# A change to a kernel

A Trainium2 kernel in raw Bass. Each change is traced through the code before it is run; then its result is given, and at the end why.

## The inputs

From the reference program:

~~~python
D_MODEL = 1024
BATCH = 1
SEQ = 256
DEPTH = 2
DEC_BATCH = 8
DEC_SEQ = 4
PAST_LEN = 2048
PAGE_SIZE = 128
D_A = D_MODEL // 2
D_B = D_MODEL // 2
CONV_A_WIDTH = 31
CONV_B_WIDTH = 3
POOL_WINDOWS = (2, 4, 8, 16)
N_POOL_GROUPS = len(POOL_WINDOWS)
POOL_GROUP = D_MODEL // N_POOL_GROUPS
POOL_HIST = max(POOL_WINDOWS) - 1
D_FF = 256 * ((8 * D_MODEL // 3 + 255) // 256)
N_EVEN = (DEPTH + 1) // 2
N_ODD = DEPTH // 2
EPS = 1e-6
kernel_name = "hybrid_conv_pool_macaron_decode_step"
_drawn_inputs = setup_inputs
def setup_inputs(seed: int = 0) -> dict:
    key = jax.random.key(seed)
    ks = jax.random.split(key, 24)
    f32 = jnp.float32
    nrm = lambda k, shape, s: jax.random.normal(k, shape, f32) * s
    return {
        "x_prompt": nrm(ks[0], (BATCH, SEQ, D_MODEL), 1.0),
        "x_sample": nrm(ks[1], (DEC_BATCH, DEC_SEQ, D_MODEL), 1.0),
        "state_conv_a": nrm(ks[2], (N_EVEN, DEC_BATCH, CONV_A_WIDTH - 1, D_A), 0.5),
        "state_conv_b": nrm(ks[3], (N_EVEN, DEC_BATCH, CONV_B_WIDTH - 1, D_B), 0.5),
        "state_pool": nrm(ks[4], (N_ODD, DEC_BATCH, POOL_HIST, D_MODEL), 1.0),
        "norm_g": 1.0 + nrm(ks[5], (DEPTH, 3, D_MODEL), 0.02),
        "ffn_w_in": nrm(ks[6], (DEPTH, 2, D_MODEL, 2 * D_FF), D_MODEL ** -0.5),
        "ffn_w_out": nrm(ks[7], (DEPTH, 2, D_FF, D_MODEL), D_FF ** -0.5),
        "mix_w_in": nrm(ks[8], (N_EVEN, D_MODEL, 2 * D_A + 3 * D_B), D_MODEL ** -0.5),
        "conv_a_w": nrm(ks[9], (N_EVEN, CONV_A_WIDTH, D_A), CONV_A_WIDTH ** -0.5),
        "conv_a_b": nrm(ks[10], (N_EVEN, D_A), 0.02),
        "ln_a_g": 1.0 + nrm(ks[11], (N_EVEN, D_A), 0.02),
        "ln_a_b": nrm(ks[12], (N_EVEN, D_A), 0.02),
        "conv_b_w": nrm(ks[13], (N_EVEN, CONV_B_WIDTH, D_B), CONV_B_WIDTH ** -0.5),
        "mix_w_out": nrm(ks[14], (N_EVEN, D_A + D_B, D_MODEL), (D_A + D_B) ** -0.5),
        "pool_w": nrm(ks[15], (N_ODD, N_POOL_GROUPS, POOL_GROUP, POOL_GROUP), POOL_GROUP ** -0.5),
        "pool_b": nrm(ks[16], (N_ODD, D_MODEL), 0.02),
        "pool_scale": 0.5 + nrm(ks[17], (N_ODD, D_MODEL), 0.05),
        "final_norm_g": 1.0 + nrm(ks[18], (D_MODEL,), 0.02),
    }
def setup_inputs(seed=0):
    import zlib
    import numpy as np
    out = dict(_drawn_inputs(seed))
    spreads = {}
    factors = {'conv_a_b': 3.808, 'ln_a_g': 6.301, 'ln_a_b': 8.0, 'pool_b': 7.922, 'final_norm_g': 2.905}
    for name, (base, spread) in spreads.items():
        noise = np.random.default_rng([zlib.crc32(name.encode()), seed]).standard_normal(out[name].shape)
        drawn = base * np.exp(spread * noise) if base else spread * noise
        out[name] = __import__('jax').numpy.asarray(drawn.astype(out[name].dtype))
    for name, factor in factors.items():
        out[name] = (out[name] * factor).astype(out[name].dtype)
    return out
~~~

## The kernel

This version passes the check below. Parts that the changes do not touch are left out, as marked.

~~~python
from contextlib import ExitStack
import concourse.bass as bass
from concourse import mybir
F32 = mybir.dt.float32
F32R = mybir.dt.float32r
ALU = mybir.AluOpType
ACT = mybir.ActivationFunctionType
P = 128
PROMPT, SEQS, STEP = 256, 8, 4
T = PROMPT + SEQS * STEP
D = 1024
KD = D // P
DFF = 2816
KF = DFF // P
DA = 512
KA = DA // P
TAPS_A, TAPS_B = 31, 3
HA, HB, HC = TAPS_A - 1, TAPS_B - 1, 15
WINDOWS = (2, 4, 8, 16)
EPS = 1e-6
RING, SLOT = 4, 2048
UNITS = KF // 2
IN_CHUNKS = 2 * UNITS
QUARTERS = 4
Q_SPLIT = ((0, 6), (6, 12), (12, 18), (18, 22))
OUT_CHUNKS = QUARTERS * len(Q_SPLIT)
FFN_CHUNKS = IN_CHUNKS + OUT_CHUNKS
A_UNITS = 10
A_CHUNKS = A_UNITS + 4
FFN_BASE = (0, FFN_CHUNKS + A_CHUNKS, 2 * FFN_CHUNKS + A_CHUNKS, 3 * FFN_CHUNKS + A_CHUNKS + 1)
A_BASE = FFN_CHUNKS
C_BASE = 3 * FFN_CHUNKS + A_CHUNKS
CHUNKS = C_BASE + 1 + FFN_CHUNKS
SPLIT_NORMS = (0, 1, 2, 3, 4, 5)
DIRECT_NORMS = (0, 1, 2, 3, 4, 5)
FFN_NORM = (0, 2, 3, 5)
NEXT_NORM = (1, 3, 4, 6)
FIRST_IN = 3 * (((0, 0), (1, 0), (0, 1), (1, 1)),) + (((0, 0), (0, 1), (1, 0), (1, 1)),)
SUM_STEPS = KD - 1
R_BANK = 2
A_OUT_BANK = (3, 0, 1, 2, 4, 5, 6, 7)
C_BANK = (0, 1, 2, 3, 5, 6, 7, 4)
PC_G, PC_WA, PC_BA, PC_LG, PC_LB, PC_WB, PC_PB, PC_PS = 0, 56, 180, 184, 188, 192, 204, 212
PARAMS = 220
def sum_bank(n):
    return 3 if n > 0 else 5
def stat_bank(n):
    return 4 if n != 5 else 7
def out_bank(m):
    return 4 + m % 4
def build(nc, a):
    ctx = ExitStack()
    with ctx:
        def sb(name, shape, dt=F32):
            return ctx.enter_context(nc.sbuf_tensor(name, shape, dt))
        def sem(name):
            return ctx.enter_context(nc.semaphore(name))
        w_raw = sb("w_raw", [P, RING, SLOT])
        w_hi = sb("w_hi", [P, RING, SLOT], F32R)
        w_lo = sb("w_lo", [P, RING, SLOT], F32R)
        x = sb("x", [P, KD, T])
        x_hi = sb("x_hi", [P, KD, T], F32R)
        x_lo = sb("x_lo", [P, KD, T], F32R)
        h_hi = sb("h_hi", [P, KF, T], F32R)
        h_lo = sb("h_lo", [P, KF, T], F32R)
        gate_buf = sb("gate_buf", [P, 4, T])
        scaled, acted = gate_buf[:, 0:2, :], gate_buf[:, 2:4, :]
        norm_buf = sb("norm_buf", [P, 4, T])
        squares, rms, square_sum = norm_buf[:, 0:2, :], norm_buf[:, 2, :], norm_buf[:, 3, :]
        r = sb("r", [P, T])
        ones = sb("ones", [P, P])
        ident = sb("ident", [P, P])
        taps_hi = sb("taps_hi", [P, TAPS_A], F32R)
        taps_lo = sb("taps_lo", [P, TAPS_A])
        eps = sb("eps", [P, 1])
        primed = sb("primed", [P, 1])
        par = sb("par_sb", [P, PARAMS])
        bias_scaled = sb("bias_scaled", [P, KD])
        count_i = sb("count_i", [P, HC], mybir.dt.int32)
        inv_count = sb("inv_count", [P, len(WINDOWS), HC])
        head = sb("head", [P, 2, HC])
        mix = sb("mix", [P, 5760])
        psum = ctx.enter_context(nc.psum_tensor("psum", [P, 8, 512], F32))
        ea_w, eb_w = HA + PROMPT + SEQS * (HA + STEP), HB + PROMPT + SEQS * (HB + STEP)
        ext_a = mix[:, 0:KA * ea_w].rearrange("p (i n) -> p i n", i=KA)
        eb0 = KA * ea_w
        ext_b = mix[:, eb0:eb0 + KA * eb_w].rearrange("p (i n) -> p i n", i=KA)
        y0 = eb0 + KA * eb_w
        y_a = mix[:, y0:y0 + KA * T].rearrange("p (i n) -> p i n", i=KA)
        y_b = mix[:, y0 + KA * T:y0 + 2 * KA * T].rearrange("p (i n) -> p i n", i=KA)
        ln_sq = y_b
        inverse_std = square_sum
        row_hi, row_lo = (h[:, 0:2, :].rearrange("p a b -> p (a b)")[:, 0:HA + PROMPT] for h in (h_hi, h_lo))
        diag_hi, diag_lo = (
            h[:, KD:KF, :].rearrange("p a b -> p (a b)")[:, 0:TAPS_A * P].rearrange("p (k n) -> p k n", k=TAPS_A)
            for h in (h_hi, h_lo))
        n_prod = SEQS * STEP * TAPS_A
        tap_prod = norm_buf[:, :, :].rearrange("p a b -> p (a b)")[:, 0:n_prod].rearrange(
            "p (s t k) -> p s t k", s=SEQS, t=STEP)
        n_hist = SEQS * HC
        n_tail = HC + SEQS * STEP
        ec_w = HC + PROMPT + SEQS * (HC + STEP)
        taken = [0]
        def of_mix(tiles, n):
            taken[0] += tiles * n
            return mix[:, taken[0] - tiles * n:taken[0]].rearrange("p (i n) -> p i n", i=tiles)
        state_c = of_mix(KD, SEQS * (HC + STEP)).rearrange("p i (s n) -> p (i s) n", s=SEQS)
        prompt_tail = of_mix(KD, HC)
        xg_tail = of_mix(KD, n_tail)
        y_out = mix[:, taken[0]:taken[0] + KD * T].rearrange("p (i n) -> p i n", i=KD)
        ext_c = of_mix(KD, ec_w)
        c_squares = of_mix(2, T)
        c_square = [c_squares[:, m % 2, :] for m in range(4)] + [norm_buf[:, m, :] for m in range(4)]
        win = [buf[:, :, :].rearrange("p a b -> p (a b)")[:, 0:2 * ec_w].rearrange("p (i n) -> p i n", i=2)
               for buf in (gate_buf, norm_buf)]
        ext_pair = [ext_c[:, 2 * g:2 * g + 2, :] for g in range(4)]
        win_raw = w_raw[:, C_BASE % RING, 0:2 * ec_w].rearrange("p (i n) -> p i n", i=2)
        pool_win = {1: (win[1], win_raw), 3: (ext_pair[0], ext_pair[1], ext_pair[0], ext_pair[1])}
        def prompt_of(ext, i, hist, at, n=PROMPT):
            return ext[:, i, at:at + n]
        def sample_of(ext, i, hist, at, n=STEP):
            s = ext[:, i, hist + PROMPT:hist + PROMPT + SEQS * (hist + STEP)]
            return s.rearrange("p (s n) -> p s n", s=SEQS)[:, :, at:at + n]
        def bank(b, lo=0, hi=T):
            return psum[:, b, lo:hi]
        def sample_cols(ap):
            return ap.rearrange("p (s n) -> p s n", s=SEQS)
        def pcol(c):
            return par[:, c:c + 1]
        w_landed = [sem(f"w_landed{i}") for i in range(RING)]
        w_high = sem("w_high")
        w_low = sem("w_low")
        w_used = sem("w_used")
        w_first = sem("w_first")
        first_high = sem("first_high")
        first_low = sem("first_low")
        x_landed = [sem(f"x_landed{i}") for i in range(2)]
        par_landed = sem("par_landed")
        hist_ab_landed = sem("hist_ab_landed")
        hist_c_landed = sem("hist_c_landed")
        consts_set = sem("consts_set")
        pads_set = sem("pads_set")
        count_set = sem("count_set")
        x_new = sem("x_new")
        xg_ready = sem("xg_ready")
        x_high = sem("x_high")
        x_low = sem("x_low")
        squared = sem("squared")
        sum_step = sem("sum_step")
        stat_full = sem("stat_full")
        rms_ready = sem("rms_ready")
        r_ready = sem("r_ready")
        pair_full = sem("pair_full")
        gate_scaled = sem("gate_scaled")
        up_scaled = sem("up_scaled")
        gate_acted = sem("gate_acted")
        hid_ready = sem("hid_ready")
        hid_high = sem("hid_high")
        out_full = sem("out_full")
        hid_low = sem("hid_low")
        a_gate_scaled = sem("a_gate_scaled")
        a_gate_acted = sem("a_gate_acted")
        a_evacuated = sem("a_evacuated")
        conv_prompt = sem("conv_prompt")
        tap_products = sem("tap_products")
        taps_high = sem("taps_high")
        taps_low = sem("taps_low")
        diag_ready = sem("diag_ready")
        row_high = sem("row_high")
        row_low = sem("row_low")
        conv_pe_full = sem("conv_pe_full")
        conv_pe_ready = sem("conv_pe_ready")
        ident_zero = sem("ident_zero")
        ident_set = sem("ident_set")
        conv_sample_sum = sem("conv_sample_sum")
        conv_sample = sem("conv_sample")
        prime_done = sem("prime_done")
        y_ready = sem("y_ready")
        y_high = sem("y_high")
        y_low = sem("y_low")
        ln_sum_full = sem("ln_sum_full")
        ln_centred = sem("ln_centred")
        ln_squared = sem("ln_squared")
        ln_var_full = sem("ln_var_full")
        ln_std_ready = sem("ln_std_ready")
        ln_scaled = sem("ln_scaled")
        a_out_full = sem("a_out_full")
        a_state_out = sem("a_state_out")
        c_full = sem("c_full")
        c_hist_ready = sem("c_hist_ready")
        c_evacuated = sem("c_evacuated")
        window_step = sem("window_step")
        square_added = sem("square_added")
        tail_ready = sem("tail_ready")
        state_ready = sem("state_ready")
        c_state_out = sem("c_state_out")
        y_done = sem("y_done")
        out_stored = sem("out_stored")
        own = sem("own")
        block = ctx.enter_context(nc.Block())
        def x_low_count(n, tiles):
            return KD * SPLIT_NORMS.index(n) + tiles
        def x_new_count(n, tiles):
            return KD * (n - 1) + tiles
        def xg_count(n, tiles):
            return KD * (n - 1) + tiles
        @block.sync
        def _(sp):
            def slot_free(c, more=0):
                sp.wait_ge(w_low, c - RING + 1 + more)
                if c == C_BASE + RING:
                    sp.wait_ge(x_new, x_new_count(5, 4))
            def load(c, dst0, src0, dst1, src1):
                sp.dma_start(dst0, src0).then_inc(w_landed[c % RING], 16)
                sp.dma_start(dst1, src1).then_inc(w_landed[c % RING], 16)
            def load_in(f, c, half, unit):
                w = a["ffn_w_in"][f // 2, f % 2].rearrange("(k p) (g n) -> p k g n", p=P, g=2)
                dst = w_raw[:, c % RING, :].rearrange("p (k g n) -> p k g n", k=4, g=2)
                k = slice(4 * half, 4 * half + 4)
                cols = bass.ds(unit * 2 * P, 2 * P)
                load(c, dst[:, :, 0, :], w[:, k, 0, cols], dst[:, :, 1, :], w[:, k, 1, cols])
            def first_loads():
                w = a["ffn_w_in"][0, 0].rearrange("(k p) (g n) -> p k g n", p=P, g=2)
                dst = w_raw[:, 0, :].rearrange("p (k g n) -> p k g n", k=4, g=2)
                for half, landed in ((0, w_first), (1, w_landed[0])):
                    k = slice(2 * half, 2 * half + 2)
                    for g in range(2):
                        sp.dma_start(dst[:, k, g, :], w[:, k, g, 0:2 * P]).then_inc(landed, 16)
                    tiles = slice(4 * half, 4 * half + 4)
                    sp.dma_start(x[:, tiles, :], a["x_t"][:, tiles, :]).then_inc(x_landed[half], 16)
            def load_out(f, c, part, quarter):
                w = a["ffn_w_out"][f // 2, f % 2].rearrange("(k p) n -> p k n", p=P)
                k0, k1 = Q_SPLIT[part]
                km = (k0 + k1) // 2
                dst = w_raw[:, c % RING, 0:(k1 - k0) * 2 * P].rearrange("p (k n) -> p k n", n=2 * P)
                cols = bass.ds(quarter * 2 * P, 2 * P)
                load(c, dst[:, 0:km - k0, :], w[:, k0:km, cols], dst[:, km - k0:k1 - k0, :], w[:, km:k1, cols])
# ... lines 238 to 279 left out
            def mixer_c():
                slot_free(C_BASE)
                w = a["pool_w"][0].rearrange("g (k p) n -> p (g k) n", p=P)
                dst = w_raw[:, C_BASE % RING, :].rearrange("p (k n) -> p k n", k=KD)
                load(C_BASE, dst[:, 0:4, :], w[:, 0:4, :], dst[:, 4:8, :], w[:, 4:8, :])
            def history_ab():
                for i in range(KA):
                    sp.dma_start(sample_of(ext_a, i, HA, 0, HA), a["hist_a"][:, i, :, :]).then_inc(hist_ab_landed, 16)
                    sp.dma_start(sample_of(ext_b, i, HB, 0, HB), a["hist_b"][:, i, :, :]).then_inc(hist_ab_landed, 16)
            def mixer_a_state():
                sp.wait_ge(a_evacuated, 2 * KA)
                sp.wait_ge(hist_ab_landed, 16 * 2 * KA)
                for i in range(KA):
                    sp.dma_start(a["new_a_prompt"][:, i, :], ext_a[:, i, PROMPT:PROMPT + HA]).then_inc(a_state_out, 16)
                    sp.dma_start(a["new_a_sample"][:, i, :, :], sample_of(ext_a, i, HA, STEP, HA)).then_inc(a_state_out, 16)
                    sp.dma_start(a["new_b_prompt"][:, i, :], ext_b[:, i, PROMPT:PROMPT + HB]).then_inc(a_state_out, 16)
                    sp.dma_start(a["new_b_sample"][:, i, :, :], sample_of(ext_b, i, HB, STEP, HB)).then_inc(a_state_out, 16)
            def history_c():
                sp.wait_ge(a_state_out, 16 * 4 * KA)
                sp.wait_ge(y_low, KD)
                sp.dma_start(state_c[:, :, 0:HC], a["hist_c"].rearrange("p i s n -> p (i s) n")).then_inc(hist_c_landed, 16)
            def mixer_c_state():
                sp.wait_ge(state_ready, 2)
                sp.dma_start(a["new_c_prompt"], prompt_tail).then_inc(c_state_out, 16)
                sp.dma_start(a["new_c_sample"].rearrange("p i s n -> p (i s) n"),
                             state_c[:, :, STEP:HC + STEP]).then_inc(c_state_out, 16)
# ... lines 306 to 323 left out
            def low(c, n, more=0):
                pool.wait_ge(w_high, c + 1 + more)
                s = c % RING
                pool.tensor_tensor(w_lo[:, s, 0:n], w_raw[:, s, 0:n], w_hi[:, s, 0:n].bitcast(F32),
                                   ALU.subtract).then_inc(w_low, 1)
# ... lines 329 to 332 left out
            def first(c):
                for k in range(4):
                    if k < 3:
                        pool.wait_ge(first_high, 3 * c + k + 1)
                    else:
                        pool.wait_ge(w_high, c + 1)
                    cols = slice(k * 4 * P, (k + 1) * 4 * P)
                    pool.tensor_tensor(w_lo[:, c, cols], w_raw[:, c, cols], w_hi[:, c, cols].bitcast(F32),
                                       ALU.subtract).then_inc(first_low if k < 3 else w_low, 1)
# ... lines 342 to 377 left out
            def new_state_c():
                pool.wait_ge(tail_ready, KD)
                pool.wait_ge(r_ready, 5)
                pool.wait_ge(hist_c_landed, 16)
                tail_r = r[:, PROMPT - HC:PROMPT].unsqueeze(1).broadcast_to([P, KD, HC])
                pool.tensor_tensor(prompt_tail, xg_tail[:, :, 0:HC], tail_r, ALU.mult).then_inc(state_ready, 1)
                sample_r = sample_cols(r[:, PROMPT:T]).unsqueeze(1).broadcast_to([P, KD, SEQS, STEP])
                pool.tensor_tensor(state_c[:, :, HC:HC + STEP].rearrange("p (i s) n -> p i s n", s=SEQS),
                                   xg_tail[:, :, HC:n_tail].rearrange("p i (s n) -> p i s n", s=SEQS),
                                   sample_r, ALU.mult).then_inc(state_ready, 1)
            def tap_product(i):
                pool.wait_ge(a_evacuated, i + 1)
                if i == 0:
                    pool.wait_ge(par_landed, 16)
                    pool.wait_ge(hist_ab_landed, 16 * 2 * KA)
                else:
                    pool.wait_ge(conv_sample_sum, i)
                row = sample_of(ext_a, i, HA, 0)
                under = bass.AP(row.tensor, row.offset, [[5760, P], [HA + STEP, SEQS], [1, STEP], [1, TAPS_A]])
                taps = par[:, PC_WA + TAPS_A * i:PC_WA + TAPS_A * (i + 1)]
                taps = taps.unsqueeze(1).unsqueeze(1).broadcast_to([P, SEQS, STEP, TAPS_A])
                pool.tensor_tensor(tap_prod, under, taps, ALU.mult).then_inc(tap_products, 1)
# ... lines 400 to 416 left out
        def chunk_cols(c):
            for base in FFN_BASE:
                if base + IN_CHUNKS <= c < base + FFN_CHUNKS:
                    k0, k1 = Q_SPLIT[(c - base - IN_CHUNKS) % 4]
                    return (k1 - k0) * 2 * P
            return SLOT
        @block.scalar
        def _(act):
            def high(c, i=None):
                if c >= CHUNKS:
                    return
                more = 0 if i is None else i
                n = chunk_cols(c)
                act.wait_ge(w_landed[c % RING], 32 * (c // RING + 1) + 32 * more)
                if c >= RING:
                    act.wait_ge(w_used, c - RING + 1 + RING * more)
                act.activation(w_hi[:, c % RING, 0:n], w_raw[:, c % RING, 0:n], ACT.Copy).then_inc(w_high, 1)
            def high_part(n, m):
                if n == 0:
                    act.wait_ge(x_landed[m // 4], 16)
                else:
                    act.wait_ge(x_new, x_new_count(n, m + 1))
                if n in DIRECT_NORMS:
                    act.activation(x_hi[:, m, :], x[:, m, :], ACT.Copy,
                                   scale=pcol(PC_G + KD * n + m)).then_inc(x_high, 1)
                elif n in SPLIT_NORMS:
                    act.wait_ge(xg_ready, xg_count(n, m + 1))
                    b = A_OUT_BANK[m] if n == 2 else out_bank(m)
                    act.activation(x_hi[:, m, :], bank(b), ACT.Copy).then_inc(x_high, 1)
# ... lines 446 to 459 left out
            def norm_tile(n, m):
                high_part(n, m)
                square(n, m)
            def tail(m):
                act.activation(xg_tail[:, m, :], x[:, m, PROMPT - HC:T], ACT.Copy,
                               scale=pcol(PC_G + KD * 4 + m)).then_inc(tail_ready, 1)
            primes = [0]
            def prime(func):
                if primes[0]:
                    act.wait_ge(prime_done, primes[0])
                primes[0] += 1
                act.activation(primed[:, :], eps[:, :], func).then_inc(prime_done, 1)
            def root(n):
                act.wait_ge(stat_full, n + 1)
                act.activation(rms, bank(stat_bank(n)), ACT.Sqrt, bias=eps[:, :],
                               scale=1.0 / D).then_inc(rms_ready, 1)
            def hidden(f, b, z, j, pairs_before):
                act.wait_ge(gate_scaled, pairs_before + 1)
                act.activation(acted[:, z, :], scaled[:, z, :], ACT.Silu).then_inc(gate_acted, 1)
                act.wait_ge(hid_ready, pairs_before + 1)
                act.activation(h_hi[:, j, :], bank(b), ACT.Copy).then_inc(hid_high, 1)
            def hidden_at(f, p, i=None):
                b = 4 * (p // 2 % 2) + 2 * (p % 2)
                if i is None:
                    hidden(f, b, p % 2, p, KF * f + p)
                else:
                    hidden(f, b, p % 2, bass.ds(4 * i + p, 1), 4 * i + (KF * f + p))
# ... lines 487 to 524 left out
            def split_y(k, src):
                act.activation(h_hi[:, k, :], src, ACT.Copy).then_inc(y_high, 1)
# ... lines 527 to 603 left out
            def first(c, k):
                act.wait_ge(w_first if (c, k) in ((0, 0), (0, 1)) else w_landed[c], 32)
                cols = slice(k * 4 * P, (k + 1) * 4 * P)
                act.activation(w_hi[:, c, cols], w_raw[:, c, cols], ACT.Copy).then_inc(first_high if k < 3 else w_high, 1)
# ... lines 608 to 629 left out
            def product(b, s, col, hi, lo, k, first, last):
                w_h, w_l = w_hi[:, s, col:col + P], w_lo[:, s, col:col + P]
                pe.matmul(bank(b), w_h, hi[:, k, :], start=first, stop=False)
                pe.matmul(bank(b), w_h, lo[:, k, :], start=False, stop=False)
                return pe.matmul(bank(b), w_l, hi[:, k, :], start=False, stop=last)
            def add_square(m):
                pe.wait_ge(squared, KD * 5 + m + 1)
                pe.matmul(bank(stat_bank(5)), ones[:, :], c_square[m], start=m == 0,
                          stop=False).then_inc(square_added, 1)
            def stat(n):
                pe.wait_ge(sum_step, SUM_STEPS * (n + 1))
                pe.matmul(bank(stat_bank(n)), ones[:, :], square_sum if n != 5 else c_square[4], start=n != 5, stop=True).then_inc(stat_full, 1)
# ... lines 642 to 745 left out
                def late_part(c):
                    for k in range(KA):
                        pe.wait_ge(y_low, KA + k + 1)
                        for m in range(KA):
                            mm = product(A_OUT_BANK[m], c % RING, k * 512 + m * P, h_hi, h_lo, k, False, k == KA - 1)
                            if k == KA - 1 and m < KA - 1:
                                mm.then_inc(a_out_full, 1)
                    mm.then_inc(w_used, 2)
                def part(c, tiles, k_base, first):
                    for m in tiles:
                        for k in range(KA):
                            mm = product(A_OUT_BANK[m], c % RING, k * 512 + m % 4 * P, h_hi, h_lo, k_base + k,
                                         first and k == 0, not first and k == KA - 1)
                        if not first and m % 4 < 3:
                            mm.then_inc(a_out_full, 1)
                    return mm
                def add_channels(i):
                    if i == PE_TILE:
                        pe.wait_ge(conv_pe_ready, 1)
                    else:
                        pe.wait_ge(conv_prompt, CONV_STEPS * (i + 1))
                    pe.wait_ge(conv_sample, i + 1)
                    return pe.matmul(bank(4), ones[:, :], y_a[:, i, :], start=i == 0, stop=i == KA - 1)
# ... lines 769 to 824 left out
        def _(dve):
            steps = [0]
            def mark(ins):
                steps[0] += 1
                ins.then_inc(own, 1)
            def settle():
                dve.wait_ge(own, steps[0])
            def xg(n, m):
                b = A_OUT_BANK[m] if n == 2 else out_bank(m)
                dve.wait_ge(x_new, x_new_count(n, m + 1))
                dve.tensor_scalar(bank(b), x[:, m, :], pcol(PC_G + KD * n + m), None, ALU.mult).then_inc(xg_ready, 1)
            def close_tile(n, m):
                low_part(n, m)
                add_squares(n, m)
            def low_part(n, m):
                if n in DIRECT_NORMS:
                    dve.wait_ge(x_high, x_low_count(n, m + 1))
                    dve.scalar_tensor_tensor(out=x_lo[:, m, :], in0=x[:, m, :], scalar=pcol(PC_G + KD * n + m),
                                             in1=x_hi[:, m, :].bitcast(F32), op0=ALU.mult,
                                             op1=ALU.subtract).then_inc(x_low, 1)
                elif n in SPLIT_NORMS:
                    b = A_OUT_BANK[m] if n == 2 else out_bank(m)
                    dve.wait_ge(x_high, x_low_count(n, m + 1))
                    dve.tensor_tensor(x_lo[:, m, :], bank(b), x_hi[:, m, :].bitcast(F32), ALU.subtract).then_inc(x_low, 1)
            def add_squares(n, m):
                if m > 0:
                    dve.wait_ge(squared, KD * n + m + 1)
                    if m > 1:
                        dve.wait_ge(sum_step, SUM_STEPS * n + m - 1)
                    dst = square_sum if m == KD - 1 else bank(sum_bank(n))
                    dve.tensor_tensor(dst, bank(sum_bank(n)), squares[:, m % 2, :], ALU.add).then_inc(sum_step, 1)
            def inverse(n, dst):
                dve.wait_ge(rms_ready, n + 1)
                dve.reciprocal(dst, rms).then_inc(r_ready, 1)
                dve.wait_ge(r_ready, n + 1)
# ... lines 860 to 873 left out
            def ffn(f):
# ... lines 875 to 885 left out
                for q in range(QUARTERS):
                    for m in (2 * q, 2 * q + 1):
# ... lines 888 to 891 left out
                        dve.scalar_tensor_tensor(out=x[:, m, :], in0=bank(out_bank(m)), scalar=0.5, in1=x[:, m, :],
                                                 op0=ALU.mult, op1=ALU.add).then_inc(x_new, 1)
                        if n in SPLIT_NORMS and n not in DIRECT_NORMS:
                            xg(n, m)
                    if n == 4:
# ... lines 897 to 904 left out
            def glu(v):
                b = 2 * (v % 2)
                dve.wait_ge(w_used, A_BASE + v + 1)
                dve.tensor_tensor(scaled[:, v % 2, :], bank(b + 1), r[:, :], ALU.mult).then_inc(a_gate_scaled, 1)
                mark(dve.tensor_tensor(bank(b), bank(b), r[:, :], ALU.mult))
                dve.wait_ge(a_gate_acted, v + 1)
                settle()
                mark(dve.tensor_tensor(prompt_of(ext_a, v, HA, HA), bank(b, 0, PROMPT), acted[:, v % 2, 0:PROMPT],
                                       ALU.mult))
                dve.tensor_tensor(sample_of(ext_a, v, HA, HA), sample_cols(bank(b, PROMPT, T)),
                                  sample_cols(acted[:, v % 2, PROMPT:T]), ALU.mult).then_inc(a_evacuated, 1)
# ... lines 916 to 931 left out
            def sum_taps(i):
                dve.wait_ge(tap_products, i + 1)
                res = y_a[:, i, PROMPT:T]
                dve.tensor_reduce(sample_cols(res), tap_prod, mybir.AxisListType.X, ALU.add).then_inc(conv_sample_sum, 1)
                dve.wait_ge(conv_sample_sum, i + 1)
                dve.tensor_scalar(res, res, pcol(PC_BA + i), None, ALU.add).then_inc(conv_sample, 1)
# ... lines 938 to 1010 left out
                def add_out(m):
                    if m % 4 == 3:
                        dve.wait_ge(w_used, A_BASE + A_UNITS + m // 4 * 2 + 2)
                    else:
                        dve.wait_ge(a_out_full, 3 * (m // 4) + m % 4 + 1)
                    dve.tensor_tensor(x[:, m, :], bank(A_OUT_BANK[m]), x[:, m, :], ALU.add).then_inc(x_new, 1)
                    xg(2, m)
# ... lines 1018 to 1022 left out
            def prepare_c():
                dve.wait_ge(a_state_out, 16 * 4 * KA)
                mark(dve.memset(ext_c[:, :, 0:HC], 0.0))
                dve.wait_ge(count_set, 1)
                mark(dve.tensor_copy(inv_count[:, 0, :], count_i[:, :]))
                settle()
                for g in (3, 2, 1, 0):
                    mark(dve.tensor_scalar(inv_count[:, g, :], inv_count[:, 0, :], float(WINDOWS[g]), None, ALU.min))
                settle()
                mark(dve.reciprocal(inv_count[:, :, :], inv_count[:, :, :]))
                mark(dve.tensor_tensor(bias_scaled[:, :], par[:, PC_PB:PC_PB + KD], par[:, PC_PS:PC_PS + KD], ALU.mult))
# ... lines 1034 to 1036 left out
                def scaled_out(m):
                    b, ps = C_BANK[m], pcol(PC_PS + m)
                    dve.wait_ge(c_hist_ready, m + 1)
                    mark(dve.scalar_tensor_tensor(out=prompt_of(ext_c, m, HC, HC), in0=bank(b, 0, PROMPT), scalar=ps,
                                                  in1=r[:, 0:PROMPT], op0=ALU.mult, op1=ALU.mult))
                    dve.scalar_tensor_tensor(out=sample_of(ext_c, m, HC, HC), in0=sample_cols(bank(b, PROMPT, T)),
                                             scalar=ps, in1=sample_cols(r[:, PROMPT:T]), op0=ALU.mult,
                                             op1=ALU.mult).then_inc(c_evacuated, 1)
                def less_own(m):
                    bias = bias_scaled[:, m:m + 1]
                    mark(dve.scalar_tensor_tensor(out=x[:, m, 0:PROMPT], in0=x[:, m, 0:PROMPT], scalar=bias,
                                                  in1=prompt_of(ext_c, m, HC, HC), op0=ALU.add, op1=ALU.subtract))
                    mark(dve.scalar_tensor_tensor(out=sample_cols(x[:, m, PROMPT:T]), in0=sample_cols(x[:, m, PROMPT:T]),
                                                  scalar=bias, in1=sample_of(ext_c, m, HC, HC), op0=ALU.add,
                                                  op1=ALU.subtract))
# ... lines 1052 to 1109 left out
            def final():
                inverse(6, bank(R_BANK))
                for m in range(KD):
                    dve.scalar_tensor_tensor(out=y_out[:, m, :], in0=x[:, m, :], scalar=pcol(PC_G + KD * 6 + m),
                                             in1=bank(R_BANK), op0=ALU.mult, op1=ALU.mult).then_inc(y_done, 1)
# ... lines 1115 to 1124 left out
TAPS_BETWEEN = (10, 6, 8)
PE_TILE = KA - 1
PE_COLS = PC_WA + TAPS_A * PE_TILE
DIAGS_AT_ONCE = 5
CONV_STEPS = TAPS_A + 1
SUM_AT = (4, 6, 8)
ROW_AT = 9
PRODUCTS_AT = (6, 8, 10, 12)
INPUTS = {
# ... lines 1134 to 1137 left out
OUTPUTS = {
# ... lines 1139 to 1142 left out
def kernel(**inputs):
# ... lines 1144 to 1147 left out
    def by_partition(v):
        v = v.reshape(*v.shape[:-1], v.shape[-1] // P, P)
        return np.moveaxis(v, -1, 0)
# ... lines 1151 to 1159 left out
    def history(v):
        return by_partition(v).transpose(0, 3, 1, 2)
# ... lines 1162 to 1170 left out
    aps = {k: nc.dram_tensor(k, s, F32, kind="ExternalInput").ap() for k, s in INPUTS.items()}
    aps |= {k: nc.dram_tensor(k, s, F32, kind="ExternalOutput").ap() for k, s in OUTPUTS.items()}
# ... lines 1173 to 1175 left out
    def prompt_rows(v):
        return np.ascontiguousarray(v.transpose(2, 1, 0).reshape(1, 1, v.shape[2], -1))
    def sample_rows(v):
        return np.ascontiguousarray(v.transpose(2, 3, 1, 0).reshape(1, SEQS, v.shape[3], -1))
# ... lines 1180 to 1184 left out
~~~

## The check

Each version is built for the chip and then run in the instruction-level simulator with its race detector on. The run must end, and the outputs must be finite and agree with the reference within bounds. A version can fail by a data race, a semaphore race, a deadlock, NaN or inf, wrong values, a read of memory that it has not written, or a refusal by the build. The simulator fills memory that was never written with NaN and refuses most reads of bytes that still belong to an earlier tile.

## Change 1, to the kernel above

~~~diff
--- before.py
+++ after.py
@@ -32,7 +32,7 @@
 C_BASE = 3 * FFN_CHUNKS + A_CHUNKS
 CHUNKS = C_BASE + 1 + FFN_CHUNKS
 SPLIT_NORMS = (0, 1, 2, 3, 4, 5)
-DIRECT_NORMS = (0, 1, 2, 3, 4, 5)
+DIRECT_NORMS = (0, 1, 4, 5)
 FFN_NORM = (0, 2, 3, 5)
 NEXT_NORM = (1, 3, 4, 6)
 FIRST_IN = 3 * (((0, 0), (1, 0), (0, 1), (1, 1)),) + (((0, 0), (0, 1), (1, 0), (1, 1)),)
~~~

### Trace

1. The diff has one hunk. `DIRECT_NORMS` goes from `(0, 1, 2, 3, 4, 5)` to `(0, 1, 4, 5)`, so norms 2 and 3 leave it and `SPLIT_NORMS` keeps all six. The printed readers of the tuple are `high_part` (scalar), `low_part` (vector) and the `xg` guard in `ffn` (vector). Touched: `x_hi`, `x_lo`, PSUM banks `A_OUT_BANK[m]` for norm 2 and `out_bank(m)` for norm 3, semaphore `xg_ready`, and `xg_count`.

2. New branch on the scalar engine. For n = 2 or 3, `high_part` first does `act.wait_ge(x_new, x_new_count(n, m + 1))`, then falls to `elif n in SPLIT_NORMS:`, with `act.wait_ge(xg_ready, xg_count(n, m + 1))`, and copies `bank(b)` to `x_hi`. `xg_count(n, tiles)` is `KD * (n - 1) + tiles` with KD = 8. Norm 2 therefore needs 9 for m = 0, 13 for m = 4 and 16 for m = 7. Norm 3 needs 17 for m = 0 and 24 for m = 7.

3. The other semaphore in that branch: `x_new_count(2, 1)` = 9. ffn(0) raises `x_new` eight times through its unconditional `.then_inc(x_new, 1)`, and `add_out(0)` adds the ninth. That wait is met, so the `x_new` numbering still holds.

4. Who increments `xg_ready`? Only `xg`, once per call. The printed calls are `xg(2, m)` at the end of `add_out`, with no condition, and `xg(n, m)` in `ffn` under `if n in SPLIT_NORMS and n not in DIRECT_NORMS:`. `xg_count` assumes eight increments for norm 1 before norm 2 begins. Are those made?

5. For f = 0, `NEXT_NORM[0]` is 1, the norm that ffn(0) feeds. Norm 1 is still in `DIRECT_NORMS`, so the guard is false for all eight tiles and `xg_ready` stays at 0 after ffn(0). The line that binds `n` inside `ffn` is left out; `NEXT_NORM` and the `if n == 4` test beside the guard fit this reading. If `n` meant `FFN_NORM[0]` = 0, the guard would be false as well.

6. Mixer A then runs. `add_out(0)` makes `xg_ready` 1, `add_out(3)` makes it 4 and `add_out(7)` makes it 8. The scalar engine at norm 2, m = 0 waits for 9. Even with all eight calls done, the count stops one short; at m = 7 it would have to be 16.

7. Can a later increment supply the ninth? The next guarded calls are those of ffn(1), with `NEXT_NORM[1]` = 3, now outside the direct set. They follow `x` updates from `bank(out_bank(m))`, the output matmuls of that FFN. `FFN_NORM[1]` is 2, so those matmuls take the `x_hi` and `x_lo` of norm 2, and `x_hi` is exactly what the scalar engine has not written. `low_part(2, m)` on the vector engine likewise waits for `x_high` at `x_low_count(2, m + 1)` = 17, which cannot arrive. Depending on how the left-out loop interleaves `close_tile` with `add_out`, the vector engine may stop before its eighth `xg`; that only lowers the count.

8. Before the change, was this wait executed? With every norm of `SPLIT_NORMS` direct, the second arm of `high_part` was never taken, and `xg_ready` was raised by `add_out` without a printed reader. That explains why the mismatch between `xg_count` and the actual increments did no harm.

9. Other places. Operands: the scalar copy from a PSUM bank and the vector subtract with one PSUM input and one SBUF input are legal; the Trainium skill's PSUM page lets both engines read PSUM and limits a vector instruction to one PSUM tensor input. Does `xg` write the bank before the read? For norm 2, `b` is `A_OUT_BANK[m]` in all three places, so the bytes agree. Reuse of those banks by later matmuls lies partly in left-out lines, but norm 2 does not get that far. Norm 0 and norm 1 are direct and unchanged.

10. Could a left-out `xg` call repair the count? The parts of `mixer_a` and `ffn` not printed might hold one, though the guard is `ffn`'s evident place for it. On the printed lines, eight increments precede a wait for nine, and the remaining ones depend on that wait. No order of the engines changes this. The forecast is a deadlock at norm 2, tile 0, with the scalar, vector and tensor engines waiting on one another, met before any value could be compared.

Verdict before the run: it deadlocks (chance of passing: 3 in 100).

### Result

The version deadlocked.

~~~text
DeadlockException: Deadlock detected!
simulate(): machine quiescent with 16 timeline(s) still parked — deadlock:
  core 0 I-1560: parked on SemWait { wait: SyncWait { sync_type: semaphore, id: 119, ant_name: Some("xg_ready"), wait_mode: sem_ge_imm, wait_value: Some(9), wait_reg: None }, receive_overhead_ns: 8 }
  core 0 I-4084: parked on SemWait { wait: SyncWait { sync_type: semaphore, id: 121, ant_name: Some("x_low"), wait_mode: sem_ge_imm, wait_value: Some(20), wait_reg: None }, receive_overhead_ns: 12 }
  core 0 I-7201: parked on SemWait { wait: SyncWait { sync_type: semaphore, id: 120, ant_name: Some("x_high"), wait_mode: sem_ge_imm, wait_value: Some(17), wait_reg: None }, receive_overhead_ns: 7 }
[cut]
~~~

## Trying a fix

Steps 4 to 6 found this fault: `xg_ready` waits for 9, the `xg_count(2, 1)` of I-1560, and gets at most 8. The parked `x_high` 17 and `x_low` 20 follow from it. The count must start at norm 2, the first that calls `xg`.

~~~diff
--- before.py
+++ after.py
@@ -204,5 +204,5 @@
             return KD * (n - 1) + tiles
         def xg_count(n, tiles):
-            return KD * (n - 1) + tiles
+            return KD * (n - 2) + tiles
         @block.sync
         def _(sp):
~~~

Norm 2 now waits for 1 to 8 and norm 3 for 9 to 16, which `add_out` and the guarded call in `ffn(1)` supply. The risk is what the deadlock hid: `sum_bank(2)` is bank 3, also `A_OUT_BANK[0]`, and `out_bank(m)` repeats for m + 4 in norm 3. Both now have readers whose guards lie, if anywhere, in left-out lines. That makes a race about as likely as a pass. Chance of passing: 52 in 100.

The patched version passed the check.

The run confirms the recount: with `KD * (n - 2) + tiles` the waits of norms 2 and 3 are met, and no race showed on bank 3 or on the banks of `out_bank(m)`. The forecast was too sweeping in placing every guard in left-out lines: in the printed `close_tile`, `low_part` waits for `x_high`, and so for the scalar copy out of the bank, before `add_squares` writes bank 3. The guards of some other writers of these banks, such as the output matmuls, are not printed. It was not run on a chip. This cures the fault without added order and keeps the change whole. The 2 in `xg_count` is fixed, though: a `DIRECT_NORMS` with another first norm that calls `xg` would need another offset.

## Why change 1 failed

The deciding rule comes from the code: a `wait_ge` needs that many increments, so a cumulative target may count only the stages that still signal. `KD * (n - 1)` also counted norm 1, which is direct and makes no `xg` call. Before the change every norm of `SPLIT_NORMS` was direct, so `high_part` never executed this wait. A chip would hang too, since the Trainium skill's page on debugging hangs lists unsatisfiable semaphore waits as a cause.

The trace in hindsight. The forecast was right, and steps 4 to 6 decided it; they hold. Step 7 is wrong in a detail: the output matmuls contract over the KF = 22 hidden tiles (`Q_SPLIT` runs to 22), so they take `h_hi` and `h_lo`. The `x_hi` and `x_lo` of norm 2 reach them only through that FFN's input matmuls, so the dependence stands. Step 8 is wrong that `xg_ready` had no printed reader: `high_part` has one, which was not executed before the change.

Steps 5 and 10 rested on left-out lines of `ffn` and `mixer_a`: the binding of `n`, and whether an unseen `xg` call might add a ninth increment. The deadlock shows that the ninth never came. The pass of the patched version, whose norm 3 waits for 9 to 16, fits the reading that ffn(1) makes the guarded calls. Step 9 left the reuse of the banks open; the patched version reached those lines and passed.

To carry over. When a constant selects which stages take a path that signals a semaphore, recompute each wait's cumulative target against the increments those stages still make, above all when the target assumes that an earlier stage signalled.
